# A change to a kernel

A Trainium2 kernel in raw Bass. Each change is traced through the code before it is run; then its result is given, and at the end why.

## The inputs

From the reference program:

~~~python
D_MODEL = 2048
BATCH = 1
SEQ = 512
DEPTH = 2
DEC_BATCH = 8
DEC_SEQ = 1
PAST_LEN = 2048
PAGE_SIZE = 128
N_EVEN = (DEPTH + 1) // 2
N_ODD = DEPTH // 2
BRANCH = D_MODEL // 2
HA = 4
DVA = BRANCH // HA
DKA = DVA // 2
GLA_RANK = 16
GLA_TAU = 16.0
GLA_CHUNK = 64
HB = 4
DVB = BRANCH // HB
DKB = DVB // 2
RET_CHUNK = 128
ROPE_BASE = 10000.0
HC = 8
DC = BRANCH // HC
SB_BLOCK = 128
SB_OFFSET_NEAR = 4.0
SB_OFFSET_FAR = 10.0
DG = 8
DGC = BRANCH // DG
D_CHUNK = 128
RMS_EPS = 1e-6
EVEN_SIZES = (HA * DKA, HA * DKA, HA * DVA, GLA_RANK, HA * DVA, HB * DKB, HB * DKB, HB * DVB, HB * DVB)
ODD_SIZES = (HC * DC, HC * DC, HC * DC, HC * DC, BRANCH, BRANCH, BRANCH)
W_EVEN = HA * DVA + HB * DVB
W_ODD = HC * DC + BRANCH
kernel_name = 'hybrid_gla_retnet_stickbreak_chunkmlp_step'
~~~

The reference program's inputs, by name, type and shape:

~~~text
x_prompt: float32 [1, 512, 2048]
x_sample: float32 [8, 1, 2048]
state_gla: float32 [1, 8, 4, 128, 256]
state_ret: float32 [1, 8, 4, 128, 256]
cache_k: float32 [1, 160, 128, 8, 128]
cache_v: float32 [1, 160, 128, 8, 128]
page_table: int32 [8, 16]
c_prompt: float32 [1, 2048]
c_sample: float32 [8, 2048]
e_norm_g: float32 [1, 2048]
e_w_ada: float32 [1, 2048, 6144]
e_b_ada: float32 [1, 6144]
e_w_in: float32 [1, 2048, 6160]
e_w_a2: float32 [1, 16, 512]
e_b_a: float32 [1, 512]
e_gla_norm_g: float32 [1, 1024]
e_ret_norm_g: float32 [1, 1024]
e_w_out: float32 [1, 2048, 2048]
o_norm_g: float32 [1, 2048]
o_w_ada: float32 [1, 2048, 6144]
o_b_ada: float32 [1, 6144]
o_w_in: float32 [1, 2048, 7168]
o_q_norm_g: float32 [1, 128]
o_k_norm_g: float32 [1, 128]
o_sb_offset: float32 [1, 8]
o_v_norm_g: float32 [1, 1024]
o_w_s: float32 [1, 8, 128, 128]
o_b_s: float32 [1, 8, 128]
o_w_out: float32 [1, 2048, 2048]
~~~

## The kernel

This version passes the check below. Parts that the changes do not touch are left out, as marked.

~~~python
from contextlib import ExitStack
import numpy as np
import concourse.bass as bass
from concourse import mybir
F32 = mybir.dt.float32
F32R = mybir.dt.float32r
I32 = mybir.dt.int32
ALU = mybir.AluOpType
ACT = mybir.ActivationFunctionType
P = 128
D = 2048
KC = D // P
T = 512
NB = 8
N = T + NB
HALF = N // 2
NT = T // P
HEADS = 4
# ... lines 19 to 21 left out
NPAGE, PAGE, NPOOL = 16, 128, 160
# ... lines 23 to 35 left out
T_RA, T_L0, T_OUT0, T_L1A, T_L1B, T_OUT1 = 0, 1, 49, 65, 81, 121
RAW_DEPTH = 4
TILE, MOD = "tile", "mod"
MOD_ORDER = [MOD] * 4
# ... lines 40 to 42 left out
OUT_ORDER = [TILE] * 2
# ... lines 44 to 46 left out
def constants():
# ... lines 48 to 66 left out
    pos = np.concatenate([np.arange(T), np.full(NB, NPAGE * PAGE)]).astype(np.float32)
# ... lines 68 to 72 left out
    lg = np.log1p(-np.exp2(-5.0 - np.arange(HEADS)))
    rel = np.arange(T) % CH - (CH // 2 - 1)
    m, last = CH // 2, CH
    sm = np.zeros((HEADS, 32))
# ... lines 77 to 83 left out
def build(nc, a, o, cst):
    ctx = ExitStack()
    with ctx:
        def sb(name, shape, dt=F32):
            return ctx.enter_context(nc.sbuf_tensor(name, shape, dt))
        sems = {}
        def s(name):
            if name not in sems:
                sems[name] = ctx.enter_context(nc.semaphore(name))
            return sems[name]
        xt_dram = nc.dram_tensor("xt_scratch", [P, KC, N], F32).ap()
        x1_dram = nc.dram_tensor("x1_scratch", [P, KC, N], F32).ap()
        act_hi = sb("act_hi", [P, KC, N], F32R)
        act_lo = sb("act_lo", [P, KC, N], F32R)
        wide = sb("wide", [P, KC, N])
        raw = sb("raw", [P, 5, 1024])
        w_hi = sb("w_hi", [P, 2, 1024], F32R)
        w_lo = sb("w_lo", [P, 2, 1024], F32R)
        cm = {k: sb("c_" + k, list(cst[k].shape)) for k in CHIP}
        ident = cm["ident"]
        ones = sb("ones", [P, P])
        mod = [sb("mod0", [P, 48, 9]), sb("mod1", [P, 48, 9])]
# ... lines 106 to 117 stand in the diff
        t0_at = used[0]
        tmp = [region(N) for _ in range(5)]
        base = used[0]
        la = region(NT * T).rearrange("p (t k) -> p t k", t=NT)
        rope = arena[:, base:base + 2 * N].rearrange("p (a n) -> p a n", a=2)
        decays = region(2 * T + 32)
        up, down, small = decays[:, 0:T], decays[:, T:2 * T], decays[:, 2 * T:2 * T + 32]
        vtok = region(NT * 256).rearrange("p (t d) -> p t d", t=NT)
        ktok = region(NT * P).rearrange("p (t d) -> p t d", t=NT)
        carry = region(8 * 256).rearrange("p (n d) -> p n d", n=8)
        st = region(8 * 256).rearrange("p (n d) -> p n d", n=8)
        S = region(2 * 256).rearrange("p (n d) -> p n d", n=2)
        sdec = region(32)
        lah = raw[:, 4, 0:512].rearrange("p (t k) -> p t k", t=NT)
        sct = raw[:, 4, 512:1024].rearrange("p (t k) -> p t k", t=NT)
        kmask = arena[0:NB, t0_at + N:t0_at + N + 1024].rearrange("p (b k) -> p b k", b=NB)
        srow0 = tmp[3][0:NB, 0:384]
        hs = G[5][:, 0:KC * NB].rearrange("p (c n) -> p c n", n=NB)
        used[0] = 512
        xin = region(5 * D).rearrange("p (t d) -> p t d", t=5)
        crow = region(D)
        rowa, rowb = region(P), region(P)
        csm = region(9 * KC)
        csm2 = region(9 * KC)
        wa2 = region(T)[0:RANK + 1, :]
        used[0] = base
        z = region(SB_ALL)
        za = region(SB_ALL)
        ktok1 = region(512).rearrange("p (t d) -> p t d", t=NT)
        vtok1 = region(512).rearrange("p (t d) -> p t d", t=NT)
# ... lines 148 to 154 stand in the diff
        wv = mod[0].rearrange("p c n -> p (c n)")[:, 0:128]
        pair_a = arena[:, t0_at:t0_at + 2 * N]
        pair_b = arena[:, t0_at + 2 * N:t0_at + 4 * N]
        pair_c = arena[:, t0_at + 3 * N:t0_at + 5 * N]
        g01, g23, g45 = (arena[:, 512 + 2 * N * n:512 + 2 * N * n + 2 * N] for n in range(3))
        OS = region(64).rearrange("p (h b) -> p h b", h=HC)
        GS = region(64).rearrange("p (h b) -> p h b", h=HC)
        zs = region(128)
        zsa = region(128)
        dg = za[:, 0:1024]
        orow = z[0:NB, 0:1024]
        eps = sb("eps", [P, 1])
        vla = arena[:, 512:512 + 2048]
        sda = arena[:, 512 + 2048:512 + 2080]
        ptab = sb("ptab", [1, NB * NPAGE], I32)
        yrow = arena[0:NB, base:base + D]
        yo = [arena[:, base + D + 512 * n:base + D + 512 * n + 512] for n in range(2)]
# ... lines 172 to 179 left out
        for name, first, iters, order in (("ada0", U_ADA0, 12, [MOD] * 4), ("ra", U_RA, 1, [TILE]),
                                          ("l0", U_L0, 8, L0_ORDER), ("gate1", U_GATE1, 4, MOD_ORDER),
                                          ("out0", U_OUT0, 8, OUT_ORDER),
                                          ("l1a", U_L1A, 4, L1A_ORDER), ("l1b", U_L1B, 8, L1B_ORDER),
                                          ("out1", U_OUT1, 8, OUT_ORDER)):
            units = 2 * len(order)
            tiles = 2 * order.count(TILE)
            kinds[name] = [k for k in order for _ in range(2)]
            slots = [L1B_SLOTS[u % 5] if name == "l1b" else (first + u) % 4 for u in range(units + 2)]
# ... lines 189 to 191 left out
            counts[name] = (tiles, count[TILE], units - tiles, count[MOD])
            stream += kinds[name] * iters
            count[TILE] += iters * tiles
            count[MOD] += iters * (units - tiles)
# ... lines 196 to 205 left out
            return i * per + (before + n)
        def mod_no(name, i, u):
            _, _, per, before = counts[name]
            n = sum(k is MOD for k in kinds[name][:max(u, 0)])
# ... lines 210 to 215 stand in the diff
            def body(self, i, first, per):
                self.at, self.n = self.base + (i - first) * per, 0
            def end(self, iters, per):
                assert self.n == per, (self.name, self.n)
                self.base += iters * per
                self.at, self.n = self.base, 0
# ... lines 222 to 225 left out
            def straight(self):
                self.base, self.at, self.n = self.base + self.n, self.base + self.n, 0
# ... lines 228 to 231 left out
        def _(sp):
# ... lines 233 to 254 left out
            def kind_before(name, i, u):
                if isinstance(i, int):
                    return stream[unit(name, i, u)[0] - RAW_DEPTH]
                return kinds[name][u - RAW_DEPTH]
            def units_before(name, i, u, number):
                if isinstance(i, int):
                    return stream[:unit(name, i, u)[0] - RAW_DEPTH + 1].count(TILE if number is tile_no else MOD)
                return number(name, i, u - RAW_DEPTH + 1)
            def load(name, i, u, src):
                n, sl, _ = unit(name, i, u)
                if not (isinstance(n, int) and n < RAW_DEPTH):
# ... lines 266 to 272 left out
            def load_tile(name, i, u, w, col):
                for hh in range(2):
                    load(name, i, u + hh, w[:, 8 * hh:8 * hh + 8, bass.ds(col, P)])
            def load_mod(name, i, u, w, col, pair):
                for hh in range(2):
                    k = 2 * (2 * pair + hh)
                    load(name, i, u + hh, w[:, k:k + 2, bass.ds(col, 512)])
# ... lines 280 to 290 left out
            for u in range(4):
                load("ada0", 0, u, v["e_w_ada"][:, 2 * u:2 * u + 2, 0:512])
            constant_tables()
            for u in range(4, 8):
                load("ada0", 0, u, v["e_w_ada"][:, 2 * u:2 * u + 2, 0:512])
            with sp.Fori(1, 12) as g:
                weights("ada0", g, MOD_ORDER, None, None, v["e_w_ada"], g * 512)
# ... lines 298 to 301 left out
            def ret_cols(i):
                b = HEADS
                return [i * 256 + (E_VB - 256 * b), i * 256 + (E_VB + P - 256 * b), i * P + (E_KB - P * b),
                        i * P + (E_QB - P * b), i * 256 + (E_GB - 256 * b), i * 256 + (E_GB + P - 256 * b)]
            weights("l0", 0, L0_ORDER, v["e_w_in"], gla_cols(0), v["o_w_ada"], 0)
            with sp.Fori(1, HEADS) as i:
                weights("l0", i, L0_ORDER, v["e_w_in"], gla_cols(i), v["o_w_ada"], i * 512)
            with sp.Fori(HEADS, 2 * HEADS) as i:
                weights("l0", i, L0_ORDER, v["e_w_in"], ret_cols(i), v["o_w_ada"], i * 512)
            weights("gate1", 0, MOD_ORDER, None, None, v["o_w_ada"][:, :, 2 * D:3 * D], 0)
            with sp.Fori(1, 4) as g:
                weights("gate1", g, MOD_ORDER, None, None, v["o_w_ada"][:, :, 2 * D:3 * D], g * 512)
            weights("out0", 0, OUT_ORDER, v["e_w_out"], [0, P])
            with sp.Fori(1, 8) as j:
                weights("out0", j, OUT_ORDER, v["e_w_out"], [j * 256, j * 256 + P])
            with sp.Fori(0, 4) as j:
                weights("l1a", j, L1A_ORDER, v["o_w_in"],
                        [j * 256 + O_Q, j * 256 + (O_Q + P), j * 256 + O_VD, j * 256 + (O_VD + P)])
            with sp.Fori(0, 8) as i:
                weights("l1b", i, L1B_ORDER, v["o_w_in"], [i * P + c for c in (O_U, O_GD, O_G, O_V, O_K)])
            with sp.Fori(0, 8) as j:
                weights("out1", j, OUT_ORDER, v["o_w_out"], [j * 256, j * 256 + P])
# ... lines 324 to 327 left out
        def goes_on(name, order, u, always):
            return order[u // 2] is TILE or always or (name == "l0" and u == 14)
# ... lines 330 to 336 left out
        def _(pe):
# ... lines 338 to 347 left out
            def tile_unit(name, i, u, hh, par, stage):
                b = unit_ready(name, i, u)
                for k in range(8):
# ... lines 351 to 353 left out
                    hi, lo = w_hi[:, b, P * k:P * k + P], w_lo[:, b, P * k:P * k + P]
                    for w, x in ((hi, act_hi), (hi, act_lo), (lo, act_hi)):
# ... lines 356 to 359 left out
            def mod_unit(name, i, u, k0, bank):
                _, sl, loaded = unit(name, i, u)
                pe.wait_ge(s(f"raw{sl}"), loaded)
# ... lines 363 to 372 left out
            def walk(name, i, order, tile0=None, par0=None, stage=None, group=None, late0=0, mix=None,
                     always=False):
                go_on(mix)
                t = m = 0
                fold = False
                for u in range(2 * len(order)):
                    kind, hh = order[u // 2], u % 2
                    if kind is TILE:
                        if hh == 0:
                            pe.wait_ge(s("evac"), tile0 + t - 1 + (late0 if t == 0 else 0))
                        tile_unit(name, i, u, hh, (par0 + t) % 2, stage if t == 0 else None)
                        t += hh
                    else:
                        if m == 0:
                            pe.wait_ge(s("mod_read"), group)
                        mod_unit(name, i, u, 2 * m, M[3])
                        m += 1
                    if fold:
                        mod_fold(group, M[3])
                        fold = False
                    fold = kind is MOD and m == 8
                    if goes_on(name, order, u, always):
                        go_on(mix)
                if fold:
                    mod_fold(group, M[3])
# ... lines 398 to 406 left out
            for c in range(KC):
# ... lines 408 to 413 left out
                tr(M[2 + b][:, 0:8], xin[0:NB, 4, P * c:P * c + P]).then_inc(s("xt"), 1)
# ... lines 415 to 443 left out
            def mix0(i, gla):
# ... lines 445 to 465 left out
                tr(M[0][0:NB, 2 * P:3 * P], G[1][:, T:N]).then_inc(s("v_t"), 1)
# ... lines 467 to 508 left out
                for d in range(2):
                    for b in range(NB):
# ... lines 511 to 513 left out
                last.then_inc(s("os"), 1)
# ... lines 515 to 518 left out
            def l0(i, mix=None):
                walk("l0", i, L0_ORDER, i * 6 + T_L0, 1, group=i + 12, mix=mix)
                if mix is not None:
                    finish(mix)
            l0(0)
            with pe.Fori(1, HEADS) as i:
                l0(i, mix0(i - 1, True))
            l0(HEADS, mix0(HEADS - 1, True))
            with pe.Fori(HEADS + 1, 2 * HEADS) as i:
                l0(i, mix0(i - 1, False))
            mix = mix0(2 * HEADS - 1, False)
            walk("gate1", 0, MOD_ORDER, group=20, mix=mix, always=True)
            walk("gate1", 1, MOD_ORDER, group=21, mix=mix, always=True)
            finish(mix)
            with pe.Fori(2, 4) as g:
                walk("gate1", g, MOD_ORDER, group=g + 20)
            walk("out0", 0, OUT_ORDER, T_OUT0, T_OUT0 % 2, stage=1)
            with pe.Fori(1, 8) as j:
                walk("out0", j, OUT_ORDER, j * 2 + T_OUT0, T_OUT0 % 2)
# ... lines 538 to 560 left out
            def l1a(j, stage=None, mix=None):
                walk("l1a", j, L1A_ORDER, j * 4 + T_L1A, T_L1A % 2, stage=stage, mix=mix)
            l1a(0, stage=2)
            with pe.Fori(1, 4) as j:
                l1a(j, mix=mix_qv(j - 1))
            def mix1(i, tiles, head, values, out):
                yield
                if out:
                    pe.wait_ge(s("orow"), i - 1)
                    for h in range(HC):
                        last = mm(M[3][:, 16 + h:17 + h], orow[:, P * h:P * h + P], ident[0:NB, h:h + 1])
                if head:
# ... lines 573 to 578 left out
                    tr(M[3][0:NB, P:2 * P], G[1][:, T:N])
                    tr(M[3][0:NB, 2 * P:3 * P], tmp[2][:, T:N])
                    last = tr(M[3][:, 3 * P:4 * P], ws)
                last.then_inc(s("p0"), 1)
                if tiles and head:
                    spread_queries(i)
                yield
                if head:
                    pe.wait_ge(s("kn"), i)
                    if tiles:
# ... lines 589 to 593 left out
                    tr(M[3][0:NB, 0:P], G[0][:, T:N])
                if values:
                    pe.wait_ge(s("s_rest"), i)
                    mm(M[3][:, 128:256], cm["from_key"][:, :], zsa, start=True, stop=False)
                    for j in range(1, NPAGE):
# ... lines 599 to 601 left out
                for k in range(8):
                    if head and k == 0:
# ... lines 604 to 608 left out
                        last.then_inc(s("sg"), 1)
# ... lines 610 to 629 left out
                                      start=(b == 0), stop=(b == 3))
                        last.then_inc(s("oc"), 1)
                    if values:
                        if k == 0:
# ... lines 634 to 642 stand in the diff
                                          start=(p == 0), stop=(p == NPAGE - 1))
                            last.then_inc(s("v_free"), 1)
                    yield
            def l1b(i, mix, tiles=True):
                if tiles:
                    walk("l1b", i, L1B_ORDER, i * 5 + T_L1B, T_L1B % 2, late0=1, mix=mix)
                finish(mix)
            l1b(0, mix_qv(3, True))
            l1b(1, mix1(1, True, True, True, False))
            with pe.Fori(2, HC) as i:
                l1b(i, mix1(i, True, True, True, True))
            l1b(HC, mix1(HC, False, True, True, True), False)
            l1b(HC + 1, mix1(HC + 1, False, False, False, True), False)
            def transposed(j, t):
                pe.wait_ge(s("evac"), j * 2 + (T_OUT1 + t + 1))
                if not (isinstance(j, int) and j == 0):
# ... lines 659 to 663 left out
                tr(M[2 + t][0:NB, 0:P], y[:, T:N]).then_inc(s("y1_t"), 1)
            def turn(j, first):
                yield
                if not first:
                    transposed(j - 1, 1)
                yield
                yield
# ... lines 671 to 677 stand in the diff
        def _(act):
            step = Chain(act, "act_step")
            def f(out, x, fn, **kw):
                return act.activation(out, x, fn, **kw)
            def hi(name, i, u):
                _, sl, loaded = unit(name, i, u)
                n = tile_no(name, i, u)
                act.wait_ge(s(f"raw{sl}"), loaded)
                if not (isinstance(n, int) and n < 2):
                    act.wait_ge(s("pe_tile"), n - 1)
                f(w_hi[:, tile_no(name, 0, u) % 2, :], raw[:, sl, :], ACT.Copy).then_inc(s("split_hi"), 1)
            def walk(name, i, order, mix=None, always=False, ahead=2):
                go_on(mix)
                split = split_ahead(order, ahead)
                for u in range(2 * len(order)):
                    if u in split:
                        hi(name, i, split[u])
                    if goes_on(name, order, u, always):
                        go_on(mix)
# ... lines 697 to 714 left out
            def take_mixed():
                for c in range(KC):
                    f(act_hi[:, c, :], wide[:, c, :], ACT.Copy).then_inc(s("act_hi"), 1)
            for t in range(NT):
                act.dma_start(xin[:, t, :], a["x_prompt"][0, P * t:P * t + P, :]).then_inc(s("x_in"), 16)
            act.dma_start(xin[0:NB, 4, :], a["x_sample"].rearrange("b o d -> (b o) d")).then_inc(s("x_in"), 16)
# ... lines 721 to 732 left out
            step.straight()
# ... lines 734 to 737 left out
            walk("ra", 0, [TILE])
# ... lines 739 to 747 left out
            step.straight()
            def mix0(i, gla):
                if gla:
                    f(lah, la[:, :, bass.ds(i * P, P)], ACT.Copy).then_inc(s("lah"), 1)
                yield
                if gla:
                    act.wait_ge(s("cum"), i + 1)
                    f(up, M[0], ACT.Exp)
                    f(down, M[0], ACT.Exp, scale=-1.0)
                    f(small[:, 0:24], M[1][:, 0:24], ACT.Exp)
                    f(small[:, 24:32], sdec[:, bass.ds(i * NB, NB)], ACT.Copy).then_inc(s("decay"), 1)
                act.wait_ge(s("g_clamp"), i + 1)
                sigmoid(pair_c).then_inc(s("g_sig"), 1)
                yield
                act.wait_ge(s("v_t"), i + 1)
                f(vtok[:, 0:2, :], M[1].rearrange("p (t d) -> p t d", t=2), ACT.Copy)
                f(vtok[:, 2:4, :], M[2].rearrange("p (t d) -> p t d", t=2), ACT.Copy).then_inc(s("vtok"), 1)
                yield
                act.wait_ge(s("sc"), i + 1)
                f(ktok, M[0].rearrange("p (t d) -> p t d", t=NT), ACT.Copy).then_inc(s("ktok"), 1)
                yield
                yield
                yield
                for d in range(2):
                    act.wait_ge(s("o"), i * 2 + (d + 1))
                    f(tmp[d][:, 0:T], M[2], ACT.Copy).then_inc(s("o_a"), 1)
                    yield
                yield
                act.wait_ge(s("o_a"), i * 2 + 2)
                act.wait_ge(s("o_s"), i + 1)
                f(pair_b, pair_a, ACT.Square).then_inc(s("o_sq"), 1)
                yield
                act.wait_ge(s("oss"), i + 1)
                rstd(tmp[3], M[0], M[1][:, 0:8], 256.0).then_inc(s("o_rs"), 1)
                yield
            def l0(i, mix=None, ahead=2):
                walk("l0", i, L0_ORDER, mix, ahead=ahead)
                if mix is not None:
                    finish(mix)
            l0(0)
            with act.Fori(1, HEADS) as i:
                step.body(i, 1, 3)
                l0(i, mix0(i - 1, True))
            step.end(HEADS - 1, 3)
            l0(HEADS, mix0(HEADS - 1, True))
            step.straight()
            with act.Fori(HEADS + 1, 2 * HEADS - 1) as i:
                step.body(i, HEADS + 1, 3)
                l0(i, mix0(i - 1, False))
            step.end(HEADS - 2, 3)
            l0(2 * HEADS - 1, mix0(2 * HEADS - 2, False), ahead=0)
            mix = mix0(2 * HEADS - 1, False)
            finish(mix)
            hi("out0", 0, 0)
            hi("out0", 0, 1)
            act.wait_ge(s("mixed"), 16)
            take_mixed()
            def y_squares(j):
                yield
                yield
                for t in range(2):
                    act.wait_ge(s("evac"), j * 2 + (T_OUT0 + t + 1))
                    if isinstance(j, int) and j == 0:
                        pass
# ... lines 812 to 817 left out
            def out0(j):
                mix = y_squares(j)
                walk("out0", j, OUT_ORDER, mix)
                finish(mix)
            out0(0)
            with act.Fori(1, 8) as j:
# ... lines 824 to 826 left out
            step.straight()
# ... lines 828 to 854 left out
            def l1a(j, mix=None):
                walk("l1a", j, L1A_ORDER, mix)
# ... lines 857 to 859 left out
            with act.Fori(1, 4) as j:
                step.body(j, 1, 3)
                l1a(j, mix_qv(j - 1))
            step.end(3, 3)
            def mix1(i, tiles, head, values, out):
# ... lines 865 to 871 left out
                if tiles and head:
                    take_queries(i)
                if values:
# ... lines 875 to 891 left out
                if head:
                    act.wait_ge(s("tok_a"), i)
                    act.wait_ge(s("tok_v"), i)
                    for n, (src, big, small_) in enumerate(((ktok1, a["k_prompt_out"], a["k_sample_out"]),
# ... lines 896 to 898 left out
                        act.dma_start(small_[0, :, 0, bass.ds(i - 1, 1), :].rearrange("b h d -> b (h d)"),
                                      srow[0:NB, P * n:P * n + P]).then_inc(s("kv_out"), 16)
                    act.dma_start(a["chunk_v_out"][0, :, 0, bass.ds((i - 1) * P, P)],
                                  srow[0:NB, 2 * P:3 * P]).then_inc(s("cv_out"), 16)
# ... lines 903 to 915 left out
            def l1b(i, mix, tiles=True):
                if tiles:
                    walk("l1b", i, L1B_ORDER, mix)
                finish(mix)
            l1b(0, mix_qv(3, True))
            step.straight()
            l1b(1, mix1(1, True, True, True, False))
            step.straight()
            with act.Fori(2, HC) as i:
                step.body(i, 2, 7)
                l1b(i, mix1(i, True, True, True, True))
            step.end(HC - 2, 7)
            l1b(HC, mix1(HC, False, True, True, True), False)
            act.wait_ge(s("mixed1_all"), 1)
            take_mixed()
            act.wait_ge(s("kv_out"), 64 * HC)
            def rows_out(j, first):
                def rows(j, t):
                    act.wait_ge(s("y1_t"), j * 2 + (t + 1))
                    if not (isinstance(j, int) and j == 0):
                        act.wait_ge(s(f"y_out{t}"), j * 16)
                    f(yo[t], M[t], ACT.Copy).then_inc(s("yo"), 1)
                yield
                if not first:
                    rows(j - 1, 1)
                yield
                yield
# ... lines 943 to 949 stand in the diff
            act.wait_ge(s("y_out1"), 7 * 16)
            f(yo[1], M[1], ACT.Copy).then_inc(s("yo"), 1)
        @block.vector
        def _(dve):
            step = Chain(dve, "dve_step")
            tt, ts_, stt, copy = dve.tensor_tensor, dve.tensor_scalar, dve.scalar_tensor_tensor, dve.tensor_copy
            def lo(name, i, u):
                sl = unit(name, i, u)[1]
                n = tile_no(name, i, u)
                dve.wait_ge(s("split_hi"), n + 1)
                if not (isinstance(n, int) and n < 2):
                    dve.wait_ge(s("pe_tile"), n - 1)
                b = tile_no(name, 0, u) % 2
                tt(w_lo[:, b, :], raw[:, sl, :], w_hi[:, b, :].bitcast(F32), ALU.subtract)\
                    .then_inc(s("split_lo"), 1)
# ... lines 965 to 969 left out
            def mod_add(group, layer, col, bank):
                dve.wait_ge(s("mod_col"), group + 1)
                tt(mod[layer][:, bass.ds(col, 4), :], bank[:, 0:36].rearrange("p (j n) -> p j n", j=4),
                   cols[:, bass.ds(col + C_BADA[layer], 4)].unsqueeze(2).to_broadcast([P, 4, 9]),
                   ALU.add).then_inc(s("mod_read"), 1)
            def walk(name, i, order, evac=None, par0=0, group=None, layer=None, col=None, mix=None,
                     always=False, ahead=2, late=None):
                late = late or {}
                go_on(mix)
                t = m = 0
                fold = False
                def read_out(k, u):
                    dve.wait_ge(s("pe_tile"), tile_no(name, i, u) + 1)
                    evac(k, pt[(par0 + k) % 2][:, :, 0:HALF]).then_inc(s("evac"), 1)
                split = split_ahead(order, ahead)
                for u in range(2 * len(order)):
# ... lines 986 to 997 stand in the diff
                    if order[u // 2] is MOD:
                        m += 1
                        if m == 8:
                            mod_rows(name, i, u, M[3])
                            fold = True
                    if goes_on(name, order, u, always):
                        go_on(mix)
                if fold:
                    mod_add(group, layer, col, M[3])
# ... lines 1007 to 1011 left out
            def norm(k):
# ... lines 1013 to 1015 left out
                step(tt(hs, wide[:, :, T:N], tmp[4][:, T:N].unsqueeze(1).to_broadcast([P, KC, NB]), ALU.mult))
# ... lines 1017 to 1036 left out
            def take_mixed(stage):
                for c in range(KC):
                    dve.wait_ge(s("act_hi"), 16 * stage + c + 1)
                    tt(act_lo[:, c, :], wide[:, c, :], act_hi[:, c, :].bitcast(F32), ALU.subtract)\
                        .then_inc(s("act_ready"), 1)
# ... lines 1042 to 1062 left out
            step.straight()
# ... lines 1064 to 1066 left out
            with dve.Fori(0, 4) as g:
# ... lines 1068 to 1074 left out
            lo("ra", 0, 0)
            lo("ra", 0, 1)
            step(dve.memset(ra_rows, 1.0))
            walk("ra", 0, [TILE], lambda k, x: copy(halves(G[0][0:RANK, :]), x[0:RANK]))
# ... lines 1079 to 1092 left out
            step.straight()
            def evac0(i, mixing):
                def evac(k, x):
                    to = L0_TO[k]
                    if mixing:
                        if to < 2:
                            dve.wait_ge(s("v_t"), i)
                        elif to == 3:
                            dve.wait_ge(s("sc"), i)
                        elif to == 2:
                            dve.wait_ge(s("os"), i)
                        else:
                            dve.wait_ge(s("mixed"), i * 2)
                    d = halves(G[to])
                    return ts_(d, x, SCALE, None, ALU.mult) if to == 2 else copy(d, x)
# ... lines 1108 to 1114 stand in the diff
                    dve.wait_ge(s("decay"), i + 1)
                else:
                    dve.wait_ge(s("ret_in"), i * 16 + (16 - 16 * HEADS))
                    dve.wait_ge(s("rope_in"), 16)
                    dve.wait_ge(s("swapped"), i + (1 - HEADS))
# ... lines 1120 to 1124 left out
                    dve.wait_ge(s("rotated"), i + (1 - HEADS))
# ... lines 1126 to 1131 left out
                copy(srow0, M[0][0:NB, 0:384]).then_inc(s("srow0"), 1)
                dve.wait_ge(s("srow0"), i + 1)
                tt(kmask, srow0[:, 0:P].unsqueeze(1).to_broadcast([NB, NB, P]),
                   ident[0:NB, 0:NB].unsqueeze(2).to_broadcast([NB, NB, P]), ALU.mult).then_inc(s("kmask"), 1)
# ... lines 1136 to 1141 left out
                for n in range(NCH):
# ... lines 1143 to 1147 left out
                    kv = M[n % 2][:, 128 * (n % 4 - n % 2):128 * (n % 4 - n % 2) + 256]
                    if n == 0:
                        ts_(S[:, 0, :], kv, small[:, at + 4:at + 5], None, ALU.mult).then_inc(s("s_step"), 1)
                    else:
# ... lines 1152 to 1158 stand in the diff
                        dve.wait_ge(s("s_step"), i * 8 + (n + 1))
                yield
                dve.wait_ge(s("st_in"), i * 16 + 16)
                for d in range(2):
# ... lines 1163 to 1169 left out
                dve.wait_ge(s("os"), i + 1)
# ... lines 1171 to 1176 left out
                for d in range(2):
                    step(stt(tmp[d], tmp[d], cols[:, bass.ds(i * 2 + (C_MIX + d), 1)], tmp[3], ALU.mult, ALU.mult))
                    tt(wide[:, bass.ds(i * 2 + d, 1), :].rearrange("p c n -> p (c n)"), tmp[d], G[4 + d],
                       ALU.mult).then_inc(s("mixed"), 1)
                yield
            def l0(i, mix=None, ahead=2):
                walk("l0", i, L0_ORDER, evac0(i, mix is not None), 1, group=i + 12, layer=1, col=i * 4, mix=mix,
                     ahead=ahead)
# ... lines 1185 to 1194 stand in the diff
                step.body(i, HEADS + 1, 12)
                l0(i, mix0(i - 1, False))
            step.end(HEADS - 2, 12)
            l0(2 * HEADS - 1, mix0(2 * HEADS - 2, False), ahead=0)
            mix = mix0(2 * HEADS - 1, False)
# ... lines 1200 to 1210 stand in the diff
                step(copy(halves(yt), x))
                dve.wait_ge(s(f"xj{t}"), j * 16 + (16 + l * 128))
                gate = mod[l][:, bass.ds(j * 2 + (32 + t), 1), :].rearrange("p c n -> p (c n)")
                stt(y[:, 0:T], yt[:, 0:T], gate[:, 0:1], G[t][:, 0:T], ALU.mult, ALU.add)
# ... lines 1215 to 1231 left out
            def out0(j, first=False):
# ... lines 1233 to 1236 left out
                walk("out0", j, OUT_ORDER, evac, T_OUT0 % 2, mix=mix)
# ... lines 1238 to 1240 left out
            step.straight()
            with dve.Fori(1, 8) as j:
                step.body(j, 1, 4)
                out0(j)
            step.end(7, 4)
# ... lines 1246 to 1250 left out
            step.straight()
# ... lines 1252 to 1258 left out
            def key_pages(i, k):
                if k == 0:
                    dve.wait_ge(s("qb"), i + 1)
                for p in range(2):
                    dve.wait_ge(s(f"page{p}"), i * 128 + 16 * (k + 1))
                    for h in range(HC):
                        kpage = pages[:, p, P * h:P * h + P]
# ... lines 1266 to 1268 left out
                    last.then_inc(s("k_free"), 1)
# ... lines 1270 to 1295 left out
            def l1a(j, mix=None):
                walk("l1a", j, L1A_ORDER, lambda k, x: copy(halves(G[L1A_TO[k]]), x), T_L1A % 2, mix=mix)
# ... lines 1298 to 1300 left out
            with dve.Fori(1, 4) as j:
                step.body(j, 1, 5)
                l1a(j, mix_qv(j - 1))
            step.end(3, 5)
# ... lines 1305 to 1308 left out
            def mix1(i, tiles, head, values, out):
                hd = i - 1
                if head:
                    dve.wait_ge(s("evac"), i * 5 + T_L1B)
                    dve.wait_ge(s("rv"), 1)
                    if not (isinstance(i, int) and i == 1):
# ... lines 1315 to 1320 left out
                    if tiles:
                        spread(i)
                yield
                if values:
                    dve.wait_ge(s("k_free"), i * 16)
                    zv = zs.rearrange("p (g h) -> p g h", h=HC)
                    step(stt(zv, zv, SCALE, per_head[:, 0:1, :].to_broadcast([P, NPAGE, HC]), ALU.mult, ALU.add))
# ... lines 1328 to 1334 left out
                if head:
                    dve.wait_ge(s("kv_out"), hd * 64)
                    dve.wait_ge(s("cv_out"), hd * 16)
                    copy(srow[0:NB, P:3 * P], M[3][0:NB, P:3 * P])
                    tt(wst, M[3][:, 3 * P:4 * P], cm["upto_t"][:, :], ALU.mult)
                    stt(G[0], G[0], cols[:, C_KN:C_KN + 1], tmp[0], ALU.mult, ALU.mult).then_inc(s("kn"), 1)
                if values:
# ... lines 1342 to 1344 left out
                if head:
                    dve.wait_ge(s("p1"), i)
                    tt(zs, zs, M[3][:, 128:256], ALU.subtract).then_inc(s("s_lw"), 1)
                    copy(srow[0:NB, 0:P], M[3][0:NB, 0:P])
# ... lines 1349 to 1357 left out
                for k in range(8):
                    if head and k == 0:
# ... lines 1360 to 1362 left out
                        dve.wait_ge(s("sg"), i)
# ... lines 1364 to 1379 left out
                    if tiles:
                        if k == 0 and values:
# ... lines 1382 to 1390 left out
                    if values and k == 7:
                        dve.wait_ge(s("v_free"), i * 16)
                        for h in range(2):
                            last = copy(orow[:, 512 * h:512 * h + 512], M[3][32 * h:32 * h + NB, :])
                        last.then_inc(s("orow"), 1)
                    yield
            def l1b(i, mix, tiles=True):
                if tiles:
                    walk("l1b", i, L1B_ORDER, lambda k, x: copy(halves(G[L1B_TO[k]]), x), T_L1B % 2, mix=mix,
                         late={0: (3, 1), 2: (7, 5)})
                finish(mix)
            l1b(0, mix_qv(3, True))
            l1b(1, mix1(1, True, True, True, False))
            step.straight()
            with dve.Fori(2, HC) as i:
                step.body(i, 2, 10)
                l1b(i, mix1(i, True, True, True, True))
            step.end(HC - 2, 10)
            l1b(HC, mix1(HC, False, True, True, True), False)
            l1b(HC + 1, mix1(HC + 1, False, False, False, True), False)
# ... lines 1411 to 1413 left out
            take_mixed(3)
            step.straight()
            def row(j, t):
                dve.wait_ge(s("y1_t"), j * 2 + (t + 1))
                copy(yrow[:, bass.ds(j * 256 + P * t, P)], M[2 + t][0:NB, 0:P]).then_inc(s("ys"), 1)
            def rows_out(j, first):
                yield
                if not first:
                    row(j - 1, 1)
                yield
                yield
                row(j, 0)
                yield
            def out1(j, first=False, ahead=2):
                def evac(k, x):
                    dve.wait_ge(s("evac"), j * 2 + (T_OUT1 + k))
# ... lines 1430 to 1432 left out
                mix = rows_out(j, first)
                walk("out1", j, OUT_ORDER, evac, 0, mix=mix, ahead=ahead)
            dve.wait_ge(s("act_ready"), 64)
            out1(0, True)
            step.straight()
            with dve.Fori(1, 7) as j:
                step.body(j, 1, 4)
                out1(j)
            step.end(6, 4)
            out1(7, ahead=0)
            row(7, 1)
        def layer1_pages(pool):
            pool.wait_ge(s("ptab"), 16)
            pool.wait_ge(s("st_out"), 128)
            pool.wait_ge(s("s_out"), 128)
            ck, cv = a["cache_k"][0].rearrange("n s h d -> n s (h d)"), a["cache_v"][0].rearrange("n s h d -> n s (h d)")
            def fetch(src, sample, p, slot):
# ... lines 1450 to 1486 stand in the diff
            pool.wait_ge(s("xt_a"), KC)
            pool.wait_ge(s("xt_s"), KC)
            with pool.Fori(1, 9) as g:
                pool.wait_ge(s("mod_read"), g)
                pool.sem_inc(s("pool_waited"), 1)
                pool.dma_start(xt_dram[:, bass.ds(g * 2 - 2, 2), :], wide[:, bass.ds(g * 2 - 2, 2), :])\
                    .then_inc(s("xt_out"), 16)
# ... lines 1494 to 1502 stand in the diff
                    pool.wait_ge(s("mixed"), i * 2)
                    pool.sem_inc(s("pool_waited"), 1)
                    pool.dma_start(decays, a["ret"][bass.ds(i - HEADS, 1)].rearrange("h p n -> p (h n)"))\
                        .then_inc(s("ret_in"), 16)
                for n in range(1, NCH):
                    pool.wait_ge(s("s_step"), i * 8 + n)
                    pool.sem_inc(s("pool_waited"), 1)
                    pool.tensor_scalar(carry[:, n, :], S[:, (n - 1) % 2, :],
                                       small[:, 6 * (n // 2) + n % 2:6 * (n // 2) + n % 2 + 1], None,
                                       ALU.mult).then_inc(s("carry"), 1)
                pool.wait_ge(s("s_step"), i * 8 + 8)
                pool.sem_inc(s("pool_waited"), 1)
                kind = "gla" if gla else "ret"
                h = i if gla else i - HEADS
                pool.dma_start(a[kind + "_prompt_out"][0, 0, bass.ds(h, 1)].rearrange("h k v -> k (h v)"),
                               S[:, 1, :]).then_inc(s("s_out"), 16)
                pool.wait_ge(s("st_step"), i * 8 + 8)
# ... lines 1520 to 1526 stand in the diff
            with pool.Fori(HEADS, 2 * HEADS) as i:
                mix0(i, False, "state_ret")
            pool.wait_ge(s("act_ready"), 32)
            with pool.Fori(0, 8) as j:
                for t in range(2):
                    pool.wait_ge(s("evac"), j * 2 + (T_OUT0 + t - 1))
                    pool.sem_inc(s("pool_waited"), 1)
# ... lines 1534 to 1539 left out
            def fetch_x(j, t):
                pool.wait_ge(s("evac"), j * 2 + (T_OUT1 + t - 1))
                pool.sem_inc(s("pool_waited"), 1)
                pool.dma_start(G[t], x1_dram[:, bass.ds(j * 2 + t, 1), :].rearrange("p c n -> p (c n)"))\
                    .then_inc(s(f"xj{t}"), 16)
            def store_y(j, t):
                pool.wait_ge(s("yo"), j * 2 + (t + 1))
                pool.sem_inc(s("pool_waited"), 1)
# ... lines 1548 to 1553 left out
            with pool.Fori(1, 8) as j:
# ... lines 1555 to 1562 left out
            for name, value in (("ys_out", 16), ("y_out0", 128), ("y_out1", 128), ("st_out", 128), ("s_out", 128), ("kv_out", 512),
# ... lines 1564 to 1566 left out
_INS = ["x_prompt", "x_sample", "state_gla", "state_ret", "cache_k", "cache_v", "page_table",
# ... lines 1568 to 1570 left out
_OUTS = [("y_prompt", (1, T, D)), ("y_sample", (NB, 1, D)),
         ("gla_prompt", (1, 1, HEADS, P, 256)), ("gla_sample", (1, NB, HEADS, P, 256)),
         ("ret_prompt", (1, 1, HEADS, P, 256)), ("ret_sample", (1, NB, HEADS, P, 256)),
         ("k_prompt", (1, 1, T, HC, P)), ("v_prompt", (1, 1, T, HC, P)),
         ("k_sample", (1, NB, 1, HC, P)), ("v_sample", (1, NB, 1, HC, P)), ("chunk_v", (1, NB, 1, BR))]
# ... lines 1576 to 1595 left out
~~~

## The check

Each version is built for the chip and then run in the instruction-level simulator with its race detector on. The run must end, and the outputs must be finite and agree with the reference within bounds. A version can fail by a data race, a semaphore race, a deadlock, NaN or inf, wrong values, a read of memory that it has not written, or a refusal by the build. The simulator fills memory that was never written with NaN and refuses most reads of bytes that still belong to an earlier tile.

## Change 1, to the kernel above

~~~diff
--- before.py
+++ after.py
@@ -106,12 +106,12 @@
         cols = sb("cols", [P, 154])
         per_head = sb("per_head", [P, 3, HC])
         cond = sb("cond", [P, KC, 9])
-        arena = sb("arena", [P, 15600])
+        arena = sb("arena", [P, 16600])
         used = [0]
         def region(n):
             at = used[0]
             used[0] += n
-            assert used[0] <= 15600, used[0]
+            assert used[0] <= 16600, used[0]
             return arena[:, at:at + n]
         mrow = region(512)
         G = [region(N) for _ in range(6)]
@@ -148,7 +148,7 @@
         vntok = tmp[2][:, 0:T].rearrange("p (t d) -> p t d", t=NT)
         wst = region(P)
         ws = region(P)
-        pages = region(4 * 1024).rearrange("p (n d) -> p n d", n=4)
+        pages = region(5 * 1024).rearrange("p (n d) -> p n d", n=5)
         srow = mrow[:, 128:512]
         brow = mrow
         qb = region(1024)
@@ -210,6 +210,14 @@
             if u < 0:
                 n = -sum(k is MOD for k in kinds[name][u:])
             return i * per + (before + n)
+        def key_slot(p):
+            return p % 2, p // 2 + 1
+        def value_slot(p, keys):
+            return (2 + p % 3, p // 3 + 1) if keys else ((p + 2) % 5, p // 5 + 1)
+        def value_loads(i, slot, keys):
+            if keys:
+                return (i - 1) * (6 if slot == 2 else 5)
+            return 8 * NB if slot < 2 else (NB - 1) * (6 if slot == 2 else 5)
         class Chain:
             def __init__(self, eng, name):
                 self.eng, self.name, self.base, self.at, self.n = eng, name, 0, 0, 0
@@ -634,9 +642,8 @@
                             pe.wait_ge(s("s_weight"), i)
                             pe.wait_ge(s("tok_v"), i)
                         for p in (2 * k, 2 * k + 1):
-                            slot, loaded = (2 + p % 2, (i - 1) * 8 + (k + 1)) if tiles else \
-                                ((p + 2) % 4, (64 if p % 4 >= 2 else 56) + p // 4 + 1)
-                            pe.wait_ge(s(f"page{slot}"), loaded * 16)
+                            slot, load = value_slot(p, tiles)
+                            pe.wait_ge(s(f"page{slot}"), value_loads(i, slot, tiles) * 16 + load * 16)
                             for h in range(2):
                                 last = mm(M[3][32 * h:32 * h + NB, :], wv[:, 8 * p:8 * p + 8],
                                           pages[:, slot, 512 * h:512 * h + 512],
@@ -671,7 +678,8 @@
                 transposed(j, 0)
                 yield
             walk("out1", 0, OUT_ORDER, T_OUT1, 0, stage=3, mix=turn(0, True))
-            with pe.Fori(1, 8) as j:
+            walk("out1", 1, OUT_ORDER, T_OUT1 + 2, 0, mix=turn(1, False))
+            with pe.Fori(2, 8) as j:
                 walk("out1", j, OUT_ORDER, j * 2 + T_OUT1, 0, mix=turn(j, False))
             transposed(7, 1)
         @block.scalar
@@ -943,7 +951,8 @@
                 rows(j, 0)
                 yield
             walk("out1", 0, OUT_ORDER, rows_out(0, True))
-            with act.Fori(1, 7) as j:
+            walk("out1", 1, OUT_ORDER, rows_out(1, False))
+            with act.Fori(2, 7) as j:
                 walk("out1", j, OUT_ORDER, rows_out(j, False))
             walk("out1", 7, OUT_ORDER, rows_out(7, False), ahead=0)
             act.wait_ge(s("y1_t"), 16)
@@ -986,12 +995,14 @@
                     for k, (at, last) in late.items():
                         if u == at:
                             read_out(k, last)
-                    if u in split:
+                    if u in split and name != "l1b":
                         lo(name, i, split[u])
                     if order[u // 2] is TILE and u % 2 == 1:
                         if t not in late:
                             read_out(t, u)
                         t += 1
+                    if u in split and name == "l1b":
+                        lo(name, i, split[u])
                     if fold:
                         mod_add(group, layer, col, M[3])
                         fold = False
@@ -1108,7 +1119,8 @@
                 return evac
             def mix0(i, gla):
                 dve.wait_ge(s("evac"), i * 6 + (T_L0 + 6))
-                dve.wait_ge(s("mixed"), i * 2)
+                if not (isinstance(i, int) and i == 0):
+                    dve.wait_ge(s("mixed"), i * 2)
                 ts_(pair_c, g45, -40.0, None, ALU.max).then_inc(s("g_clamp"), 1)
                 yield
                 if gla:
@@ -1152,7 +1164,7 @@
                         step(ts_(tmp[4][:, 0:256], kv, small[:, at + 4:at + 5], None, ALU.mult))
                         if n >= 2:
                             dve.wait_ge(s("carry"), i * 7 + (n - 1))
-                        elif n == 1:
+                        elif n == 1 and not (isinstance(i, int) and i == 0):
                             dve.wait_ge(s("s_out"), i * 16)
                         stt(S[:, n % 2, :], S[:, (n - 1) % 2, :], small[:, at + 2:at + 3], tmp[4][:, 0:256],
                             ALU.mult, ALU.add).then_inc(s("s_step"), 1)
@@ -1185,10 +1197,12 @@
                 if mix is not None:
                     finish(mix)
             l0(0)
-            with dve.Fori(1, HEADS) as i:
-                step.body(i, 1, 10)
+            l0(1, mix0(0, True))
+            step.straight()
+            with dve.Fori(2, HEADS) as i:
+                step.body(i, 2, 10)
                 l0(i, mix0(i - 1, True))
-            step.end(HEADS - 1, 10)
+            step.end(HEADS - 2, 10)
             l0(HEADS, mix0(HEADS - 1, True))
             step.straight()
             with dve.Fori(HEADS + 1, 2 * HEADS - 1) as i:
@@ -1200,11 +1214,11 @@
             for g in range(2):
                 walk("gate1", g, MOD_ORDER, group=g + 20, layer=1, col=4 * g + 32, mix=mix, always=True)
             finish(mix)
-            with dve.Fori(2, 4) as g:
-                walk("gate1", g, MOD_ORDER, group=g + 20, layer=1, col=g * 4 + 32)
             lo("out0", 0, 0)
             lo("out0", 0, 1)
             take_mixed(1)
+            with dve.Fori(2, 4) as g:
+                walk("gate1", g, MOD_ORDER, group=g + 20, layer=1, col=g * 4 + 32)
             step.straight()
             def residual(l, x, j, t, y):
                 yt = tmp[t]
@@ -1450,37 +1464,44 @@
                 page = pool.value_load(ptab[0:1, bass.ds(sample * NPAGE + p, 1)], min_val=0, max_val=NPOOL - 1)
                 pool.dma_start(pages[:, slot, :], src[bass.ds(page, 1)].rearrange("n s d -> (n s) d"))\
                     .then_inc(s(f"page{slot}"), 16)
+            def value_page(i, p, keys):
+                slot, load = value_slot(p, keys)
+                if not keys and slot < 2 and load == 1:
+                    pool.wait_ge(s("k_free"), 128)
+                elif load > 1:
+                    pool.wait_ge(s("v_free"), (i - 1) * 16 + (p - (3 if keys else 5) + 1))
+                    pool.sem_inc(s("pool_waited"), 1)
+                elif not (isinstance(i, int) and i == 1):
+                    pool.wait_ge(s("v_free"), (i - 1) * 16 - (0, 2, 1)[p])
+                    pool.sem_inc(s("pool_waited"), 1)
+                fetch(cv, i - 1, p, slot)
             def body(i, keys, values):
+                if values:
+                    value_page(i, 0, keys)
                 for k in range(8):
-                    for x in range(2):
-                        if values and not keys:
-                            p = 2 * k + x
-                            if 2 <= p < 4:
-                                pool.wait_ge(s("k_free"), 128)
-                            else:
-                                pool.wait_ge(s("v_free"), 112 + max(p - 3, 0))
+                    for p in (2 * k + 1, 2 * k + 2):
+                        if values and p < NPAGE:
+                            value_page(i, p, keys)
+                    for p in (2 * k, 2 * k + 1):
+                        if keys:
+                            if k:
+                                pool.wait_ge(s("k_free"), i * 16 + (p - 1))
                                 pool.sem_inc(s("pool_waited"), 1)
-                            fetch(cv, i - 1, p, (p + 2) % 4)
-                        elif values:
-                            pool.wait_ge(s("v_free"), (i - 1) * 16 + (2 * k + x - 1 if k else 0))
-                            pool.sem_inc(s("pool_waited"), 1)
-                            fetch(cv, i - 1, 2 * k + x, 2 + x)
-                    for x in range(2):
-                        if keys:
-                            pool.wait_ge(s("k_free"), i * 16 + (2 * k + x - 1 if k else 0))
-                            pool.sem_inc(s("pool_waited"), 1)
-                            fetch(ck, i, 2 * k + x, x)
+                            elif not (isinstance(i, int) and i == 0):
+                                pool.wait_ge(s("k_free"), i * 16)
+                                pool.sem_inc(s("pool_waited"), 1)
+                            fetch(ck, i, p, key_slot(p)[0])
                     if k == 3 and keys:
-                        pool.wait_ge(s("sg"), i)
+                        if not (isinstance(i, int) and i == 0):
+                            pool.wait_ge(s("sg"), i)
                         pool.dma_start(ws, a["o_w_s"][0, bass.ds(i, 1)].rearrange("g t s -> t (g s)"))\
                             .then_inc(s("ws_in"), 16)
                         pool.dma_start(brow[0:1, 0:P], a["o_b_s"][0, bass.ds(i, 1)]).then_inc(s("ws_in"), 16)
-            with pool.Fori(0, 1) as i:
-                body(i, True, False)
-            with pool.Fori(1, NB) as i:
+            body(0, True, False)
+            body(1, True, True)
+            with pool.Fori(2, NB) as i:
                 body(i, True, True)
-            with pool.Fori(NB, NB + 1) as i:
-                body(i, False, True)
+            body(NB, False, True)
         @block.gpsimd
         def _(pool):
             pool.dma_start(ptab[:, :], a["page_table"].rearrange("(o b) p -> o (b p)", o=1)).then_inc(s("ptab"), 16)
@@ -1494,9 +1515,10 @@
             pool.wait_ge(s("xt_out"), 128)
             pool.wait_ge(s("la_x"), 1)
             def mix0(i, gla, states):
-                pool.wait_ge(s("st_out"), i * 16)
-                pool.sem_inc(s("pool_waited"), 1)
-                pool.wait_ge(s("os"), i)
+                if not (isinstance(i, int) and i == 0):
+                    pool.wait_ge(s("st_out"), i * 16)
+                    pool.sem_inc(s("pool_waited"), 1)
+                    pool.wait_ge(s("os"), i)
                 pool.dma_start(st[:, :, :], a[states][0, :, bass.ds(i if gla else i - HEADS, 1)]
                                .rearrange("b h k v -> k b (h v)")).then_inc(s("st_in"), 16)
                 if not gla:
@@ -1520,7 +1542,8 @@
                 pool.sem_inc(s("pool_waited"), 1)
                 pool.dma_start(a[kind + "_sample_out"][0, :, bass.ds(h, 1)].rearrange("b h k v -> k b (h v)"),
                                st[:, :, :]).then_inc(s("st_out"), 16)
-            with pool.Fori(0, HEADS) as i:
+            mix0(0, True, "state_gla")
+            with pool.Fori(1, HEADS) as i:
                 mix0(i, True, "state_gla")
             pool.wait_ge(s("cum"), HEADS)
             pool.dma_start(rope, a["rope"]).then_inc(s("rope_in"), 16)
~~~

### Trace

1. Hunks in order.
- Arena 15600 to 16600 columns, with its assert; `pages` 4 to 5 slots.
- New helpers `key_slot`, `value_slot`, `value_loads`; PE value waits on `page{slot}` use the last two.
- PE and ACT `out1`: trip 1 unrolled.
- DVE `walk`: in l1b, `lo` moves behind `read_out`.
- DVE `mix0`: the `mixed` and `s_out` waits are dropped at i == 0. DVE l0: trip 1 unrolled, step count over HEADS - 2.
- DVE after the gate1 trips 0 and 1: `lo("out0",0,0)`, `lo("out0",0,1)` and `take_mixed(1)` move in front of the gate1 loop over 2 and 3.
- Pool layer 1 page fetch rewritten with a three-slot value ring and `value_page`; loops unrolled at 0, 1 and NB. Pool `mix0` waits dropped at i == 0, loop from 1.

2. Does the arena hold the fifth page? mrow 512 plus 6 x 520 gives 3632; five tmp give base 6232. z and za depend on SB_ALL, whose line is left out; if it is 1280 (ten 128-blocks), they reach 8792, ktok1 and vtok1 9816, wst and ws 10072, pages 15192, qb 16216, OS, GS, zs, zsa 16600. That equals the new assert bound exactly, and the old sum 15576 fitted 15600. Layer 0: 6232 + 2048 + 1056 + 1024 + 512 + 2048 + 2048 + 512 + 32 = 15512, under the bound.

3. Total SBUF per partition: act_hi, act_lo and wide 3 x 33280 = 99840; raw 20480; w_hi and w_lo 16384; mod 3456; cond 576; arena 66400; cols 616; per_head 96; ones 512; ptab 512; eps 4. Sum 208876, against about 208 KiB (the Trainium skill's SBUF page). That leaves about 3,950 bytes for the `cm` tables, whose list is left out. The growth is 4000 bytes. The printed lines cannot settle this; it stays as a residual risk for the build.

4. Value ring with keys: slot 2 takes p = 0,3,...,15, six loads; slots 3 and 4 take five each. At i = 1, p = 0: slot 2, load 1, PE waits page2 ≥ 0 + 16. Pool at p = 3 waits v_free ≥ 0 + (3-3+1) = 1, the release of page 0. At i = 2, p = 0 waits v_free ≥ 16 (page 15 done), p = 1 waits 14 (page 13), p = 2 waits 15 (page 14). Each is the last occupant of its slot.

5. Value ring without keys, i = 8: (p+2)%5 gives slots 2,3,4,0,1. Slots 0 and 1 have had 8 x 8 = 64 key loads each; PE adds p//5+1, and `value_loads` returns 64. Slots 2, 3, 4 have 42, 35, 35. p = 3 and 4 wait k_free ≥ 128, all keys read. p = 5 waits v_free ≥ 112 + 1, the release of page 0 in slot 2. The ring is consistent.

6. Dropped waits at i == 0: `mixed` ≥ 0, `s_out` ≥ 0, `st_out` ≥ 0, `os` ≥ 0, `k_free` ≥ 0, `sg` ≥ 0 all ask for zero, so nothing is lost. Unrolled l0(1): ten steps go into n, then `step.straight()` makes them base, and the loop body is indexed from 2 with end over 2 trips. The counts agree.

7. l1b `lo` after `read_out`: DVE now waits `pe_tile` for the tile just ended before splitting a later one. PE can finish that tile only if its own lo was issued on an earlier visit. `split_ahead` is left out, with a default ahead of 2, so the split at an odd u belongs to a later unit. The late entries (3,1) and (7,5) were already in front of `lo`. The exact margin cannot be read from the printed lines.

8. The moved `lo("out0", 0, 0)`. Question: can it complete before DVE has run gate1 trips 2 and 3? It begins `dve.wait_ge(s("split_hi"), n + 1)`. That increment comes from ACT's `hi("out0", 0, 0)`, which first executes `act.wait_ge(s(f"raw{sl}"), loaded)`, so out0 unit 0 must be in `raw`.

9. Who allows that load? SP streams in order: gate1 0, 1, 2, 3, then out0. A load with n ≥ RAW_DEPTH = 4 is tied to unit n - 4 (`stream[unit(...)[0] - RAW_DEPTH]`). The lines that emit the wait are left out, but slots are `(first + u) % 4`, so out0 unit 0 reuses the slot of gate1 trip 3, unit 4. That unit is a MOD unit and PE consumes it.

10. Can PE reach gate1 trip 3, unit 4? PE runs `walk("gate1", g, MOD_ORDER, group=g + 20)` in its loop over 2 and 3. At m == 0 it executes `pe.wait_ge(s("mod_read"), group)`. Trip 2 asks for 22, trip 3 for 23.

11. Value of `mod_read` at that point. DVE's `mod_add` gives one increment per group: ada0 groups 0 to 11, l0 groups 12 to 19, gate1 groups 20 and 21, which is 22. So trip 2 may start on PE. Its `mod_fold` for group 22 is then answered only by DVE's `mod_rows` and `mod_add` of gate1 trip 2.

12. Those now stand behind `lo("out0",0,0)` in the DVE stream. The ring is: DVE lo waits split_hi; ACT hi waits raw for out0 unit 0; SP waits for PE to consume gate1 trip 3 unit 4; PE waits mod_read ≥ 23; the 23rd increment is DVE's `mod_add` of group 22, behind the lo. Before the change DVE ran both gate1 trips first, and this wait had its producer.

13. Might another path lift it? ACT's `hi` calls sit straight after `finish(mix)` and have no other producer. No other printed line increments `mod_read`. As a load slot, the fifth raw slot belongs to L1B_SLOTS only, so lookahead is four units while a gate1 trip is eight: SP can hold at most units 0 to 3 of trip 3 while PE stands at its start. DVE executes its queue in order, so the lo cannot be passed.

14. Even if the left-out SP wait let the load go early, it would overwrite a unit of trip 3 that PE had not read; the passing code would then race, so the wait must stand.

15. The out1 unrolling on PE and ACT repeats the loop body with j = 1 (T_OUT1 + 2) and loses no wait that asks for more than zero.

16. Weighing: the cycle through `split_hi`, `raw`, PE and `mod_read` is met on every schedule, at the end of layer 0, before any new paging code. The SBUF total is the only thing that could come earlier, and the arena was sized to the column. The forecast is a hang in gate1 trip 3.

Verdict before the run: it deadlocks (chance of passing: 4 in 100).

### Result

The version deadlocked.

~~~text
DeadlockException: Deadlock detected!
simulate(): machine quiescent with 21 timeline(s) still parked — deadlock:
  Core 0: PE waits for DVE, DVE waits for ACT, ACT waits for SP, SP waits for PE.
  The program has branches, so an instruction said to be still to come may never run.
  Core 0: PE is stuck at I-4583 (Matmult, kernel.py:347): mod_row (Sem121) is 22 and must be >= 23. DVE I-11365 (TensorCopy, kernel.py:978) would add 1, but comes 23 instructions after I-11318, where DVE is stuck.
  Core 0: DVE is stuck at I-11318 (EventSemaphore, just before kernel.py:972): split_hi (Sem107) is 98 and must be >= 99. ACT I-9198 (Activation, kernel.py:689) would add 1, but comes 1 instruction after I-9197, where ACT is stuck; 69 more instructions would add to it.
  Core 0: ACT is stuck at I-9197 (EventSemaphore, just before kernel.py:689): raw2 (Sem103) is 1136 and must be >= 1168. SP I-619 (DMACopy, kernel.py:279) adds 16 on each pass of its loop, and SP is stuck in that loop at I-15111; 8 more instructions would add to it.
  Core 0: SP is stuck at I-15111 (FusedRegOps, just before kernel.py:279): pe_mod (Sem106) is 184 and must be >= 185. PE I-4550 (Matmult, kernel.py:347) adds 1 o
~~~

## Trying a fix

Steps 8, 9 and 12 found it: DVE stands at split_hi 98 of 99, ACT at raw2 1136 of 1168, SP at pe_mod 184 of 185. PE stops one wait earlier than traced, on mod_row 22 of 23. The message is cut; the fix puts gate1 trips 2 and 3 in front of lo again.

~~~diff
--- before.py
+++ after.py
@@ -1215,9 +1215,9 @@
                 walk("gate1", g, MOD_ORDER, group=g + 20, layer=1, col=4 * g + 32, mix=mix, always=True)
             finish(mix)
+            with dve.Fori(2, 4) as g:
+                walk("gate1", g, MOD_ORDER, group=g + 20, layer=1, col=g * 4 + 32)
             lo("out0", 0, 0)
             lo("out0", 0, 1)
             take_mixed(1)
-            with dve.Fori(2, 4) as g:
-                walk("gate1", g, MOD_ORDER, group=g + 20, layer=1, col=g * 4 + 32)
             step.straight()
             def residual(l, x, j, t, y):
~~~

DVE answers both remaining gate1 folds before it asks for the out0 split, so PE releases the raw slots, SP loads out0 and ACT raises split_hi. The patch adds no wait, count or space. The page rings, the l1b order and the enlarged arena now run for the first time; recounted slot releases agree, and an l1b lo waits for the same unit as read_out. A fault hidden in left-out lines remains the main risk. Chance of passing: 86 in 100.

The patched version passed the check.

The pass confirms that this order cures the deadlock and that the kept paging code passes the check; the patched version was not run on a chip. The patch puts these lines back in the order of the earlier passing kernel, and so gives up the early `lo` calls and the early `take_mixed(1)`. Keeping `take_mixed(1)` early would need ACT's `take_mixed()` before its `hi` calls. "an l1b lo waits for the same unit as read_out" rests on the left-out `split_ahead`. If it splits two units ahead, the sentence holds at the odd visits where a tile that is not late is read out. The late read-outs of tiles 0 and 2 wait for units 1 and 5, but they stood in front of `lo` before the change too.

## Why change 1 failed

The rule comes from the code, and the message confirms it: a wait must not precede, in one engine's program order, work that its own producer needs. The earlier passing kernel was protected by running both DVE gate1 trips before `lo`.

A chip would hang too: these are real semaphore waits, and the hang page names an unsatisfiable set of waits as a cause (chip not run).

The trace in hindsight. Steps 8 to 11 decided it: `lo` in front of the gate1 loop, traced back through ACT, SP and PE.

Step 12 is false in two links. "PE waits mod_read ≥ 23": PE waits in the fold of group 22. "SP waits for PE to consume gate1 trip 3 unit 4": SP has not loaded that unit, and waits for PE to consume unit 0 of trip 3. Step 16 repeats the first error where it runs the cycle through `mod_read`. Step 13, "while PE stands at its start", and step 16, "a hang in gate1 trip 3", are false likewise: PE is at the end of trip 2.

The sums in steps 2 to 5 recount correctly. Step 2's SB_ALL of 1280 was a guess, step 3 lacked the tables, and steps 7 and 9 leaned on left-out lines. The first result settles space, since the program was built, and confirms step 9's SP wait. It does not test the page ring; the patched version keeps that code, arena and l1b `lo` order, and passed. No second fault showed.

To carry over. When a split or other consumer wait is moved ahead of a loop on one engine, follow its producer back through the load ring, and check that no slot it needs is released only after work now queued behind that wait. Check also that the partner engine's order was moved to match.
